# A change to a kernel

A Trainium2 kernel in raw Bass. Each change is traced through the code before it is run; then its result is given, and at the end why.

## The inputs

From the reference program:

~~~python
D_MODEL = 1024
BATCH = 1
SEQ = 1024
DEPTH = 1
DEC_BATCH = 8
DEC_SEQ = 8
PAST_LEN = 512
PAGE_SIZE = 128
DIFF_HEADS = 8
DIFF_HEAD_DIM = 64
DIFF_V_DIM = 2 * DIFF_HEAD_DIM
ROT_DIM = DIFF_HEAD_DIM // 4
ROPE_THETA = 500000.0
Q_BLOCK = 128
RET_HEADS = 4
RET_KEY_DIM = 256
RET_VALUE_DIM = 512
RET_THETA = 10000.0
RET_CHUNK = 128
FFN_HIDDEN = ((8 * D_MODEL // 3 + 255) // 256) * 256
NORM_EPS = 1e-5
NEG_INF = -1e30
DIFF_QK_W = DIFF_HEADS * 2 * DIFF_HEAD_DIM
DIFF_V_W = DIFF_HEADS * DIFF_V_DIM
RET_QK_W = RET_HEADS * RET_KEY_DIM
RET_V_W = RET_HEADS * RET_VALUE_DIM
IN_WIDTHS = (DIFF_QK_W, DIFF_QK_W, DIFF_V_W, RET_QK_W, RET_QK_W, RET_V_W, RET_V_W, D_MODEL, D_MODEL)
IN_W = sum(IN_WIDTHS)
kernel_name = "hybrid_diffattn_retention_decode_step"
F32 = jnp.float32
_drawn_inputs = setup_inputs
def setup_inputs(seed: int = 0) -> dict:
    key = jax.random.key(seed)
    ks = jax.random.split(key, 24)
    n_pages = PAST_LEN // PAGE_SIZE
    n_used = DEC_BATCH * n_pages
    n_phys = n_used + n_used // 4
    page_table = jax.random.permutation(ks[0], n_phys)[:n_used].reshape(DEC_BATCH, n_pages).astype(jnp.int32)
    def nrm(k, shape, scale):
        return scale * jax.random.normal(k, shape, F32)
    return {
        "x_prompt": nrm(ks[1], (BATCH, SEQ, D_MODEL), 1.0),
        "x_sample": nrm(ks[2], (DEC_BATCH, DEC_SEQ, D_MODEL), 1.0),
        "cache_k": nrm(ks[3], (DEPTH, n_phys, PAGE_SIZE, DIFF_HEADS, 2, DIFF_HEAD_DIM), 1.0),
        "cache_v": nrm(ks[4], (DEPTH, n_phys, PAGE_SIZE, DIFF_HEADS, DIFF_V_DIM), 1.0),
        "state_ret": nrm(ks[5], (DEPTH, DEC_BATCH, RET_HEADS, RET_KEY_DIM, RET_VALUE_DIM), 0.5),
        "page_table": page_table,
        "norm_mix_g": 1.0 + nrm(ks[6], (DEPTH, D_MODEL), 0.02),
        "w_in": nrm(ks[7], (DEPTH, D_MODEL, IN_W), D_MODEL ** -0.5),
        "b_gate": nrm(ks[8], (DEPTH, 2 * D_MODEL), 0.02),
        "lambda_q1": nrm(ks[9], (DEPTH, DIFF_HEAD_DIM), 0.1),
        "lambda_k1": nrm(ks[10], (DEPTH, DIFF_HEAD_DIM), 0.1),
        "lambda_q2": nrm(ks[11], (DEPTH, DIFF_HEAD_DIM), 0.1),
        "lambda_k2": nrm(ks[12], (DEPTH, DIFF_HEAD_DIM), 0.1),
        "subln_g": 1.0 + nrm(ks[13], (DEPTH, DIFF_V_DIM), 0.02),
        "w_pa": nrm(ks[14], (DEPTH, DIFF_V_W, D_MODEL), DIFF_V_W ** -0.5),
        "w_pb": nrm(ks[15], (DEPTH, RET_V_W, D_MODEL), RET_V_W ** -0.5),
        "w_o": nrm(ks[16], (DEPTH, D_MODEL, D_MODEL), D_MODEL ** -0.5),
        "norm_ffn_g": 1.0 + nrm(ks[17], (DEPTH, D_MODEL), 0.02),
        "w_gu": nrm(ks[18], (DEPTH, D_MODEL, 2 * FFN_HIDDEN), D_MODEL ** -0.5),
        "w_down": nrm(ks[19], (DEPTH, FFN_HIDDEN, D_MODEL), FFN_HIDDEN ** -0.5),
        "norm_final_g": 1.0 + nrm(ks[20], (D_MODEL,), 0.02),
    }
def setup_inputs(seed=0):
    import zlib
    import numpy as np
    out = dict(_drawn_inputs(seed))
    spreads = {}
    factors = {'b_gate': 8.0,
     'lambda_q1': 8.0,
     'lambda_k1': 8.0,
     'subln_g': 6.538,
     'norm_ffn_g': 4.284,
     'norm_final_g': 2.957}
    for name, (base, spread) in spreads.items():
        noise = np.random.default_rng([zlib.crc32(name.encode()), seed]).standard_normal(out[name].shape)
        drawn = base * np.exp(spread * noise) if base else spread * noise
        out[name] = __import__('jax').numpy.asarray(drawn.astype(out[name].dtype))
    for name, factor in factors.items():
        out[name] = (out[name] * factor).astype(out[name].dtype)
    return out
~~~

## The kernel

This version passes the check below. Parts that the changes do not touch are left out, as marked.

~~~python
import math
from contextlib import ExitStack
import numpy as np
import concourse.bass as bass
from concourse import mybir
F = mybir.dt.float32
R = mybir.dt.float32r
I32 = mybir.dt.int32
BF = mybir.dt.bfloat16
ALU = mybir.AluOpType
ACT = mybir.ActivationFunctionType
AX = mybir.AxisListType
D = 1024
TP = 1024
DB, DS = 8, 8
TS = DB * DS
T = TP + TS
# ... lines 18 to 24 left out
RH, RK, RV = 4, 256, 512
CH = 128
NC = TP // CH
# ... lines 28 to 38 left out
QA, KA, VA, QR, KR, VR = 0, 1024, 2048, 3072, 4096, 5120
PW = N_TM * WN
# ... lines 41 to 100 left out
        self.i, self.per, self.at = i, per, self.n
# ... lines 102 to 112 left out
def hybrid_layer(nc, x_prompt, x_sample, cache_k, cache_v, state_ret, page_table, norm_mix_g, w_in, b_gate,
# ... lines 114 to 120 left out
    proj = nc.dram_tensor("proj", [T, PW], F).ap()
# ... lines 122 to 172 left out
    psum = ctx.enter_context(nc.psum_tensor("psum", [128, 8, 512], F))
# ... lines 174 to 198 left out
    def w_source(w):
# ... lines 200 to 203 left out
        if w < W_O:
            half, n = divmod(w - W_PB, 2)
# ... lines 206 to 208 left out
        chunk, n = divmod(w - W_DN, 2)
        k0 = sum(DOWN_K[:chunk])
        return w_down[0].rearrange("(k p) n -> p k n", p=128)[:, k0:k0 + DOWN_K[chunk], n * WN:(n + 1) * WN]
    def load_half(sp, src, h, nk=KD):
# ... lines 213 to 344 left out
        p, (full, free, bank) = rows(t), norm_banks[tag]
# ... lines 346 to 432 left out
    def sp_project(sp):
# ... lines 434 to 453 left out
        def store(i, j, t, n_roped, n_raw):
# ... lines 455 to 460 left out
            sp.dma_start(proj[t * 128:t * 128 + rows(t), bass.ds(col, WN)],
# ... lines 462 to 699 left out
    def att_rows(half, col):
        h, c = divmod(half, 2)
        return proj[c * HALF:(c + 1) * HALF, col + h * 128:col + (h + 1) * 128].rearrange("(b p) d -> p b d", p=128)
# ... lines 703 to 711 left out
    def sp_vr_attention(sp):
        def store_unit(u):
# ... lines 714 to 718 left out
            sp.dma_start(proj[t * 128:t * 128 + rows(t), VR + j * WN:VR + (j + 1) * WN],
                         edge[0:rows(t), u % 3 * WN:(u % 3 + 1) * WN]).then_inc(stored[u % 3], 16)
        def store_half(half):
            h, c = divmod(half, 2)
            sp.wait_ge(a_ready, half + 1)
            sp.dma_start(a_t[h * 128:(h + 1) * 128, c * HALF:(c + 1) * HALF], a_out[half % 2]).then_inc(a_stored[half % 2], 16)
        def copy_rows(n):
# ... lines 726 to 731 left out
            sp.dma_start(out, proj[t * 128:t * 128 + rows(t), col:col + D]).then_inc(copied, 16)
# ... lines 733 to 737 left out
        for n in range(STEPS):
            h, j = divmod(n, NQ)
# ... lines 740 to 791 left out
    def pe_vr_attention(pe):
# ... lines 793 to 796 left out
        def scores(n):
            h, qb = divmod(n, NQ)
# ... lines 799 to 824 left out
        def values(n):
            h, qb = divmod(n, NQ)
# ... lines 827 to 1039 left out
    s_prob = acc1[:, 5632:5632 + PAST + DS]
# ... lines 1041 to 1048 left out
    v_own = gain[0:DS, 0:D]
# ... lines 1050 to 1076 left out
    class Beside:
# ... lines 1078 to 1080 left out
        def to(self, kg):
            while self.at is not None and self.at < kg:
                self.at = next(self.steps, None)
# ... lines 1084 to 1127 left out
    def sp_load_decode(sp):
        for s in range(3):
            sp.wait_ge(stored[s], 16 * (1 + 4 * NT // 3))
        for x, col in ((q_new, QA), (k_new, KA)):
            sp.dma_start(x, proj[TP:T, col:col + D]).then_inc(new_loaded, 16)
# ... lines 1133 to 1138 left out
    def sp_kr_decode(sp):
        def store_unit(u):
            w, t = W_KR + u // NT, u % NT
            sp.wait_ge(roped, 4 * NT + 2 + u + 1)
            sp.dma_start(proj[t * 128:t * 128 + rows(t), w * WN:(w + 1) * WN],
                         edge[0:rows(t), u % 3 * WN:(u % 3 + 1) * WN]).then_inc(stored[u % 3], 16)
        def load_own(s):
            sp.dma_start(v_own, proj[TP + DS * s:TP + DS * (s + 1), VA:VA + D]).then_inc(vo_loaded, 16)
# ... lines 1147 to 1157 left out
        beside = Beside(unit_steps())
        numbers = first_pages
        for s in range(DB):
# ... lines 1161 to 1168 left out
            for p in range(NPG):
                beside.to(at + 5 * p + 2)
# ... lines 1171 to 1174 left out
            beside.to(at + 29)
        beside.to(at + 30)
# ... lines 1177 to 1181 left out
        beside.to(math.inf)
        sp.wait_ge(s_out_t_full, DB)
        sp_load_v(sp, 1)
    def pe_kr_decode(pe):
# ... lines 1186 to 1210 left out
        def scores_new(s):
            for e in range(2):
                for j in range(4):
                    last = nc.tensor.matmul(psum[32 * j:32 * j + 32, SN, 0:DS], queries(4 * e + j),
                                            k_new_t[:, 4 * e + j, s * DS:(s + 1) * DS], start=e == 0, stop=e == 1)
            last.then_inc(s_full, 1)
        def weights(s):
            pe.wait_ge(s_comb_ready, s + 1)
            pe.wait_ge(s_mix_ready, s)
            for b in range(NPG + 1):
                m = 128 if b < NPG else DS
# ... lines 1222 to 1224 left out
        def outputs(s):
# ... lines 1226 to 1228 left out
            for p in range(NPG + 1):
                if p < NPG:
                    pe.wait_ge(pg_loaded[p], 16 * (2 * s + 2))
                for j in range(4):
# ... lines 1233 to 1236 left out
                    else:
                        last = nc.tensor.matmul(out, s_mix_t[0:DS, NPG, 16 * j:16 * j + 16], v_own[:, cols],
# ... lines 1239 to 1270 left out
    def act_kr_decode(act):
# ... lines 1272 to 1282 left out
        beside = Beside(unit_steps())
        for s in range(DB):
            at = dec_kg(s)
            for p in range(NPG):
                beside.to(at + 5 * p)
                page(s, p)
            beside.to(at + 22)
            act.wait_ge(s_max, s + 1)
            act.wait_ge(s_mix_full, s)
            nc.scalar.activation(s_prob, psum[:, ST:ST + 2, :].rearrange("p b n -> p (b n)")[:, 0:PAST + DS],
                                 ACT.Exp, bias=neg_max[0][:, 0:1], accum_out=sums[0][:, 0:1]).then_inc(s_exp, 1)
            beside.to(at + 25)
# ... lines 1295 to 1297 left out
            nc.scalar.copy(s_mix_t[0:DS, NPG, :], psum[0:DS, BM, NPG * TS:(NPG + 1) * TS]).then_inc(s_mix_ready, 1)
            beside.to(at + 29)
# ... lines 1300 to 1302 left out
        beside.to(math.inf)
    def dve_kr_decode(dve):
# ... lines 1305 to 1341 left out
        def widen(s):
            dve.wait_ge(s_full, s)
            for c in range(2):
                r = slice(c * DHD, (c + 1) * DHD)
                wide = q_wide[r, :].rearrange("p (e y) -> p e y", y=144)[:, :, 0:128].rearrange("p e (j x) -> p e j x", x=32)
                last = nc.vector.tensor_scalar(
                    wide[:, :, :, c * DS:(c + 1) * DS],
                    q_new_t[r, :, s * DS:(s + 1) * DS].rearrange("p (e j) t -> p e j t", j=4), DHD ** -0.5, None, ALU.mult)
            last.then_inc(wide_ready, 1)
        beside = Beside(unit_steps())
        widen(0)
        for s in range(DB):
            at = dec_kg(s)
            beside.to(at + 20)
            flat = psum[:, ST:ST + 2, :].rearrange("p b n -> p (b n)")
            dve.wait_ge(s_full, s + 1)
            dstep.done(nc.vector.tensor_tensor(flat[:, PAST:PAST + DS], flat[:, PAST:PAST + DS], comb[:, TS + 2:TS + 2 + DS],
                                               ALU.add))
            dstep.wait(dve)
            nc.vector.tensor_reduce(neg_max[0][:, 0:1], flat[:, 0:PAST + DS], AX.X, ALU.max, negate=True).then_inc(s_max, 1)
# ... lines 1362 to 1368 left out
            beside.to(at + 32)
            dve.wait_ge(s_out_t_full, s + 1)
            for e in range(2):
                last = nc.vector.tensor_scalar(
                    o_new.rearrange("p (j e) t -> p e j t", e=2)[:, e, :, s * DS:(s + 1) * DS],
                    psum[:, BQ, e * 136:e * 136 + 128].rearrange("p (j x) -> p j x", x=32)[:, :, 0:DS], 1.0, None,
# ... lines 1375 to 1380 left out
        beside.to(math.inf)
# ... lines 1382 to 1390 left out
    KT = RK // 128
    VT = RV // 128
    CHB = RH * NC
    BT, BO, BU, BR, BG, BN, BA = 0, 1, 2, 3, 4, 6, 7
# ... lines 1395 to 1397 left out
    assert LAG + BEAT * CHB == 24 * ROWS
# ... lines 1399 to 1405 left out
    n_state = [fm_view(128, KT, RV) for _ in range(4)]
    state = fm_view(128, KT, RV)
    r_rows = fm_view(128, RV)
    qk_t = fm_view(128, 2 * KT, 128)
    rv_in_at = fm_at[0]
    rv_in = fm_view(128, RV)
    own_v = fm_view(128, RV)
    rq_in, rk_in = fm_view(128, RK), fm_view(128, RK)
    nr_rows = fm_view(128, RV)
    nv_in = nr_rows[0:TS, :]
    rv_at = fm_at[0]
    fm_view(128, RV)
# ... lines 1418 to 1420 left out
    nqk_t = gain[:, 768:1024].rearrange("p (k n) -> p k n", n=TS)
# ... lines 1422 to 1430 left out
    rv_high, rv_low = (tail_r[:, KD * 128 + a:KD * 128 + a + RV] for a in (rv_at, rv_in_at))
    q_own = xs_flat[:, 256:512].rearrange("p (k b r) -> p k b r", k=KT, r=16)
    k_dec_high, k_dec_low = (tail_r[:, 512 + RK * s:512 + RK * (s + 1)] for s in range(2))
    SG0 = 2 * T
    own_k = edge[:, 2944:3200]
    n_decay = edge[0:TS, 3200:3200 + TS]
    r_sq = [o_square_sum[s][:, 0:1] for s in range(2)]
    nr_var = sums[0][:, 0:1]
    root_v, root_y, root_z, root_seed = (x[:, 0:1] for x in (o_var, o_rstd, o_newton, o_seed))
    rc_loaded = sem("rc_loaded")
    rv_loaded = sem("rv_loaded")
    own_k_loaded = sem("own_k_loaded")
    own_v_loaded = sem("own_v_loaded")
    gate_mul = sem("gate_mul")
    rd_loaded = [sem("rd_loaded0"), sem("rd_loaded1")]
    rg_loaded = sem("rg_loaded")
    rg_stored = sem("rg_stored")
    rt_full = sem("rt_full")
    rt_read = sem("rt_read")
    kv_split = sem("kv_split")
    qk_full = sem("qk_full")
    pt_ready = sem("pt_ready")
    upd_full = sem("upd_full")
    state_ready = sem("state_ready")
    ro_full = sem("ro_full")
    rsq_ready = sem("rsq_ready")
    rvar_ready = sem("rvar_ready")
    rnorm_ready = sem("rnorm_ready")
    rr_full = sem("rr_full")
    r_ready = sem("r_ready")
    state_stored = sem("state_stored")
    n_loaded = sem("n_loaded")
    ng_loaded = sem("ng_loaded")
    n_stored = sem("n_stored")
    ns_loaded = [sem(f"ns_loaded{s}") for s in range(4)]
    ns_stored = [sem(f"ns_stored{s}") for s in range(4)]
    nt_full = sem("nt_full")
    nt_read = sem("nt_read")
    nq_ready = sem("nq_ready")
    nqk_full = sem("nqk_full")
    np_ready = sem("np_ready")
    own_ready = sem("own_ready")
    nu_full = sem("nu_full")
    ns_ready = sem("ns_ready")
    nr_full = sem("nr_full")
    nr_read = sem("nr_read")
    nn_ready = sem("nn_ready")
    nrr_full = sem("nrr_full")
    n_ready = sem("n_ready")
    def gate_bank(q):
        return {3 * ROWS - 2: BA, 3 * ROWS - 1: BG}.get(q, BG + q % 2)
    def row_bank(c):
# ... lines 1483 to 1488 stand in the diff
    QUAD_AT = {}
    for g in range(2 * RH):
        mark = 24 * (4 * g + 1) + 14
        at = mark if g == 0 else chunk_kg(-(-(mark - 11 - LAG) // BEAT)) + 11
        QUAD_AT[at], QUAD_AT[at + 6] = 2 * g, 2 * g + 1
    STORE_AT = {at + 8 + 2 * j: (n // 2, j) for at, n in QUAD_AT.items() if n % 2 for j in range(4)}
    RELOAD_AT = {at + 9: (g + 1, j) for at, (g, j) in STORE_AT.items()}
    HIGH_AT = [3, 6, 15, 16, 18, 20, 22]
    LOW_AT = [5, 8, 17, 18, 20, 22, 23]
    LOAD_AT = {11: 3, 13: 4, 20: 5, 22: 6, 23: 7}
    def state_rows(x, i, b):
        return x[0, b, i, :, :].rearrange("(k p) e -> p k e", p=128)
    def gate_rows(x, i, n):
        return x[i * RV:(i + 1) * RV, n * 128:(n + 1) * 128].rearrange("(b e) n -> e b n", e=128)
    def sample_rows(x, i):
        return x[i * RV:(i + 1) * RV, TP:T].rearrange("(b e) n -> e b n", e=128)
    def sp_load_qk_inputs(sp, i):
        sp.wait_ge(ns_ready, 2 * DB * i)
        for x, col in ((nq_in, QR), (nk_in, KR)):
            sp.dma_start(x, proj[TP:T, i * RK + col:(i + 1) * RK + col]).then_inc(n_loaded, 16)
    def sp_load_inputs(sp, i):
        sp.dma_start(n_decay, c_ret_new[i]).then_inc(n_loaded, 16)
        sp.dma_start(n_qdec, c_ret_qdec[i]).then_inc(n_loaded, 16)
    def sp_load_own_rows(sp, i):
        sp.wait_ge(nrr_full, i)
        sp.dma_start(nv_in, proj[TP:T, i * RV + VR:(i + 1) * RV + VR]).then_inc(n_loaded, 16)
    def sp_gates(sp):
        def wait_gates(i):
            for s in range(2):
                sp.wait_ge(gate_stored[s], 16 * (1 + 2 * (i + 1)))
        def load_state(g, j):
            if g >= 1:
                sp.wait_ge(ns_stored[j], 16 * g)
            if g < 2 * RH:
                sp.dma_start(n_state[j], state_rows(state_ret, g // 2, g % 2 * 4 + j)).then_inc(ns_loaded[j], 16)
        def store_state(g, j):
            sp.wait_ge(ns_ready, 8 * g + 4 + j + 1)
            sp.dma_start(state_rows(ret_sample, g // 2, g % 2 * 4 + j), n_state[j]).then_inc(ns_stored[j], 16)
        def store_gate(row):
            s = row % 2
            sp.wait_ge(gate_ready, row + 1)
            sp.dma_start(gates[row * 128:(row + 1) * 128, :], edge[:, s * T:(s + 1) * T]).then_inc(gate_stored[s], 16)
        def load_decay(i):
            if i >= 2:
                sp.wait_ge(rnorm_ready, NC * (i - 1))
                sp.wait_ge(state_ready, 2 * NC * (i - 1))
                sp.wait_ge(ns_ready, 2 * DB * (i - 1))
            sp.dma_start(decay[i % 2], c_ret[i]).then_inc(rd_loaded[i % 2], 16)
        def load_chunk(c):
            if c >= 1:
                sp.wait_ge(rt_full, c)
                sp.wait_ge(kv_split, 4 * c - 2)
# ... lines 1541 to 1550 stand in the diff
        def load_own_keys(g):
            if g == 0:
                sp.wait_ge(bank_full, G_FM)
            sp.wait_ge(own_ready, g + 1)
            sp.wait_ge(nu_full, 8 * g)
            for j in range(4):
                sp.dma_start(own_k[32 * j:32 * j + DS, :], own_rows(g, j, RK, KR)).then_inc(own_k_loaded, 16)
        def load_own_values(g):
            sp.wait_ge(nu_full, 8 * g)
            for j in range(4):
                sp.dma_start(own_v[32 * j:32 * j + DS, :], own_rows(g, j, RV, VR)).then_inc(own_v_loaded, 16)
        def store_rows(c):
            sp.wait_ge(r_ready, c + 1)
            sp.dma_start(gate_rows(r_t, c // NC, c % NC), r_gate).then_inc(rg_stored, 16)
        def load_gate(c):
            sp.wait_ge(rg_stored, 16 * c)
            if c % NC == 0:
                wait_gates(c // NC)
            sp.dma_start(r_gate, gate_rows(gates, c // NC, c % NC)).then_inc(rg_loaded, 16)
        def gate_steps():
            for row in range(ROWS):
                g, r = divmod(row, 4)
                i = row // 8
                for x in range(24):
                    yield 24 * row + x
                    if x == 5 and row:
                        store_gate(row - 1)
                    if x == 16 and r == 1:
                        load_w(sp, W_FM + row // 4 + 2)
                    if (row, x) == (0, 9):
                        load_own_keys(0)
                    if 24 * row + x in STORE_AT:
                        store_state(*STORE_AT[24 * row + x])
                    if 24 * row + x in RELOAD_AT:
                        load_state(*RELOAD_AT[24 * row + x])
                    if (r, x) == (3, 1) and g + 1 < 2 * RH:
                        load_own_keys(g + 1)
                        load_own_values(g + 1)
                    if row % 8 == 5 and x == 9:
                        sp.wait_ge(n_stored, 16 * i)
                        wait_gates(i)
                        sp.dma_start(nr_gate, sample_rows(gates, i)).then_inc(ng_loaded, 16)
                    if row % 8 == 7 and x == 3 and i + 1 < RH:
                        sp_load_qk_inputs(sp, i + 1)
                        sp_load_inputs(sp, i + 1)
                    if row % 8 == 7 and x == 9 and i + 1 < RH:
                        sp_load_own_rows(sp, i + 1)
                    if row % 8 == 7 and x == 11:
                        sp.wait_ge(n_ready, i + 1)
                        sp.dma_start(sample_rows(r_t, i), nr_gate).then_inc(n_stored, 16)
                    if (row, x) == (ROWS - 2, 23):
                        sp.wait_ge(s_a_stored, 16)
                        for j in range(3):
                            sp.wait_ge(ns_stored[j], 16 * 2 * RH)
                        sp_refill(sp, 0, 0)
                        sp_refill(sp, 0, 1)
                    if (row, x) == (ROWS - 1, 9):
                        sp.wait_ge(ns_stored[3], 16 * 2 * RH)
                        sp_refill(sp, 0, 2)
                    if row == ROWS - 1 and x in LOAD_AT:
                        sp_refill(sp, 0, LOAD_AT[x])
            yield 24 * ROWS + 5
            sp.wait_ge(upd_full, 2 * CHB)
            sp.dma_start(edge[:, SG:SG + T], gates[G_A:G_A + 128, :]).then_inc(sg_loaded, 16)
            store_gate(ROWS - 1)
        for s in range(2):
            sp.sem_inc(gate_stored[s], 16)
        sp.wait_ge(a_ready, 2 * DH)
        for j in range(4):
            load_state(0, j)
# ... lines 1621 to 1627 stand in the diff
        beside = Beside(gate_steps())
        beside.to(LAG + 2)
        load_chunk(1)
        for c in range(CHB):
            at = chunk_kg(c)
# ... lines 1633 to 1641 stand in the diff
            if c % NC == NC - 1:
                sp.wait_ge(state_ready, 2 * c + 2)
                sp.dma_start(ret_prompt[0, 0, c // NC, :, :].rearrange("(k p) e -> p k e", p=128), state).then_inc(
                    state_stored, 16)
            beside.to(at + 16)
            if c + 2 < CHB:
                load_chunk(c + 2)
            if c % NC == 2 and 2 <= c // NC + 1 < RH:
                load_decay(c // NC + 1)
        beside.to(math.inf)
        store_rows(CHB - 1)
        sp.wait_ge(rg_stored, 16 * CHB)
        sp.wait_ge(state_stored, 16 * RH)
        sp.wait_ge(n_stored, 16 * RH)
        for s in range(2):
            sp.wait_ge(gate_stored[s], 16 * (1 + ROWS // 2))
    def pe_gates(pe):
        issued = {"inner": 0, "rows": 0, "quads": 0}
        def sample_piece(row, x):
            g, r = divmod(row, 4)
            i, m = divmod(row, 8)
            if (m, x) == (0, 12):
                pe.wait_ge(n_loaded, 80 * (i + 1) if i else 32)
                pe.wait_ge(n_ready, i)
                for src, a in ((nq_in, 0), (nk_in, KT)):
                    for b in range(KT):
                        last = nc.tensor.transpose(psum[:, BN, (a + b) * TS:(a + b + 1) * TS],
                                                   src[:, b * 128:(b + 1) * 128], ident[0:TS, 0:TS])
                last.then_inc(nt_full, 1)
# ... lines 1671 to 1677 stand in the diff
                pe.wait_ge(ns_ready, 8 * g)
                if m == 1:
                    pe.wait_ge(np_ready, i + 1)
                    pe.wait_ge(nq_ready, i + 1)
                    nc.tensor.matmul(psum[:, BA, :], np_t, nv_in, start=True, stop=False)
                for j in range(4):
                    pe.wait_ge(ns_loaded[j], 16 * (g + 1))
                for b in range(KT):
                    for j in range(4):
                        last = nc.tensor.matmul(psum[32 * j:32 * j + 16, BA, :], q_own[:, b, g % 2 * 4 + j, :],
                                                n_state[j][:, b, :], start=m == 5 and b == 0, stop=b == KT - 1)
                last.then_inc(nr_full, 1)
            if 24 * row + x in QUAD_AT:
                quad = QUAD_AT[24 * row + x]
                of, b = divmod(quad, 2)
                if b == 0:
                    pe.wait_ge(own_ready, of + 2)
                    pe.wait_ge(own_v_loaded, 64 * (of + 1))
                    pe.wait_ge(nr_read, 3 * (of // 2) + (3 if of % 2 else 1))
                pe.wait_ge(rnorm_ready, issued["inner"])
                pe.wait_ge(r_ready, issued["rows"])
                pe.wait_ge(ns_ready, 4 * quad)
                for q, bank in enumerate(QUAD_BANKS):
                    nc.tensor.matmul(psum[:, bank, :], own_k[32 * q:32 * q + DS, b * 128:(b + 1) * 128],
                                     own_v[32 * q:32 * q + DS, :], start=True, stop=True,
                                     tile_position=(32 * q, 0)).then_inc(nu_full, 1)
                issued["quads"] += 1
            if (m, x) == (7, 4):
                pe.wait_ge(nn_ready, i + 1)
                pe.wait_ge(ns_ready, 2 * DB * (i + 1))
                for v in range(VT):
                    last = nc.tensor.transpose(psum[:, BN, v * 128:(v + 1) * 128], nr_rows[:, v * 128:(v + 1) * 128],
                                               ident[:, :])
                last.then_inc(nrr_full, 1)
        def last_row():
            row = ROWS - 1
            w, m, s = W_FM + row // 4, row % 4, row // 4 % 2
            for k in range(KD):
                for c, (a, width) in enumerate(CHUNKS):
                    q = 3 * row + c
                    if k == 0 and c == 1:
                        pe.wait_ge(ns_ready, 2 * DB * RH)
                    elif k == 0:
                        pe.wait_ge(bank_free, RING + G_FM + gate_holder(q) + 1)
                    sample_piece(row, 3 * k + c)
                    for n, (wt, x) in enumerate(((w_h, xt_h1), (w_h, xt_l1), (w_l, xt_h1))):
                        last = nc.tensor.matmul(psum[:, gate_bank(q), 0:width], wt[s][:, k, m * 128:(m + 1) * 128],
                                                x[:, k, a:a + width], start=k == 0 and n == 0, stop=k == KD - 1 and n == 2)
                    if k == KD - 1:
                        last.then_inc(bank_full, 1)
                    elif c == 2:
                        last.then_inc(xt_free, 1)
                    yield
        def gate_groups():
            for q in range(3 * ROWS - 3):
                row, c = divmod(q, 3)
                w, m, s, (a, width) = W_FM + row // 4, row % 4, row // 4 % 2, CHUNKS[c]
                if q == 0:
# ... lines 1736 to 1755 left out
        def transposes(c):
            pe.wait_ge(rc_loaded, 32 * (c + 1))
            pe.wait_ge(pt_ready, c)
            for x, a in ((rq_in, 0), (rk_in, KT)):
                for k in range(KT):
# ... lines 1761 to 1763 left out
        def products(c):
            pe.wait_ge(rt_read, c + 1)
            for k in range(KT):
                last = nc.tensor.matmul(psum[:, BT, 0:128], qk_t[:, KT + k, :], qk_t[:, k, :], start=k == 0,
                                        stop=k == KT - 1)
            last.then_inc(qk_full, 1)
        def update(c, k):
# ... lines 1771 to 1774 left out
            last.then_inc(upd_full, 1)
        def inner(c):
# ... lines 1777 to 1780 left out
            for n, (weights, values) in enumerate(((p_high, rv_high), (p_low, rv_high), (p_high, rv_low))):
                last = nc.tensor.matmul(psum[:, BO, :], weights, values, start=n == 0, stop=c % NC == 0 and n == 2)
            if c % NC == 0:
                last.then_inc(ro_full, 1)
        def across(c):
            for k in range(KT):
                last = nc.tensor.matmul(psum[:, BO, :], qk_t[:, k, :], state[:, k, :], start=False, stop=k == KT - 1)
            last.then_inc(ro_full, 1)
        def rows_out(c):
# ... lines 1790 to 1793 left out
            if c == CHB - 1:
# ... lines 1795 to 1807 left out
        for c in range(CHB):
# ... lines 1809 to 1813 left out
            if c % NC:
# ... lines 1815 to 1818 left out
            if c + 1 < CHB:
                transposes(c + 1)
            gate(4)
            if c + 1 < CHB:
                products(c + 1)
            gate(7)
        rows_out(CHB - 1)
        pe.wait_ge(state_ready, 2 * CHB)
    def act_gates(act):
        def sample_piece(row, x):
            g, r = divmod(row, 4)
            i, m = divmod(row, 8)
            if (m, x) == (0, 14):
                act.wait_ge(nt_full, i + 1)
# ... lines 1833 to 1835 left out
                nc.scalar.copy(nqk_t, psum[:, BN, 0:2 * KT * TS].rearrange("p (k n) -> p k n", n=TS)).then_inc(nt_read, 1)
# ... lines 1837 to 1843 left out
                nc.scalar.copy(nr_rows, psum[:, BA, :]).then_inc(nr_read, 1)
            if (m, x) == (5, 11):
                act.wait_ge(nr_read, 3 * i + 2)
                nc.scalar.activation(psum[:, BA, :], nr_rows, ACT.Square, accum_out=nr_var).then_inc(nr_read, 1)
        def unit(q):
            row, c = divmod(q, 3)
            a, width = CHUNKS[c]
            act.wait_ge(bank_full, G_FM + q + 1)
            if row < 16:
                if c == 0:
                    act.wait_ge(gate_stored[row % 2], 16 * (row // 2 + 1))
                if q >= 2:
                    act.wait_ge(gate_mul, q - 1)
                nc.scalar.activation(edge[:, SG0 + 384 * (q % 2):SG0 + 384 * (q % 2) + width],
                                     psum[:, gate_bank(q), 0:width], ACT.Sigmoid)
                nc.scalar.copy(edge[:, row % 2 * T + a:row % 2 * T + a + width],
                               psum[:, gate_bank(q), 0:width]).then_inc(sg_ready, 1)
                act.wait_ge(sg_ready, q + 1)
                act.sem_inc(bank_free, 1)
            else:
                if c == 0:
                    act.wait_ge(gate_stored[row % 2], 16 * (row // 2 + 1))
                    if row == 16:
                        act.wait_ge(gate_mul, 48)
                        act.wait_ge(const_loaded, 48)
                nc.scalar.activation(edge[:, row % 2 * T + a:row % 2 * T + a + width], psum[:, gate_bank(q), 0:width],
                                     ACT.Sigmoid, bias=bias[:, row - 16:row - 15]).then_inc(bank_free, 1)
                if c == 2:
                    act.wait_ge(bank_free, RING + G_FM + q + 1)
                    act.sem_inc(gate_ready, 1)
        def gate_steps():
            for row in range(ROWS):
                for x in range(24):
                    yield 24 * row + x
                    if x % 8 == 0 and (row or x) and (row < ROWS - 1 or x == 0):
                        unit(3 * row + x // 8 - 1)
                    sample_piece(row, x)
                    if row == ROWS - 1 and x in HIGH_AT:
                        act_refill(act, 0, HIGH_AT.index(x))
            yield 24 * ROWS
            for c in range(3):
                unit(3 * ROWS - 3 + c)
            act_refill(act, 0, KD - 1)
        beside = Beside(gate_steps())
        def chunk_t(c):
            act.wait_ge(rt_full, c + 1)
            act.wait_ge(ro_full, c)
            nc.scalar.copy(qk_t, psum[:, BT, :].rearrange("p (k n) -> p k n", n=128)).then_inc(rt_read, 1)
        def chunk_decay(c):
            i = c // NC
            act.wait_ge(rd_loaded[i % 2], 16 * (i // 2 + 1))
# ... lines 1895 to 1900 stand in the diff
            nc.scalar.copy(rv_high, rv_in).then_inc(kv_split, 1)
        beside.to(LAG - 7)
        chunk_t(0)
        chunk_decay(0)
        beside.to(LAG - 3)
        values_high(0)
        for c in range(CHB):
            at = chunk_kg(c)
            beside.to(at + 4)
            act.wait_ge(ro_full, c + 1)
            act.wait_ge(rr_full, c)
            act.wait_ge(rvar_ready, c - 1 if c else 0)
            nc.scalar.activation(r_rows, psum[:, BO, :], ACT.Square, scale=decay[c // NC % 2][:, 128:129],
# ... lines 1914 to 1919 stand in the diff
                beside.to(at + 13)
                values_high(c + 1)
        beside.to(math.inf)
    def dve_root(dve, z, seed):
        v, y = root_v, root_y
        dstep.wait(dve)
        dstep.done(nc.vector.tensor_scalar(seed, v.bitcast(I32), 1, None, ALU.logical_shift_right))
        dstep.wait(dve)
        dstep.done(nc.vector.tensor_scalar(y.bitcast(I32), seed, -1.0, float(0x5f3759df), ALU.mult, ALU.add))
        dstep.wait(dve)
        for c in (-3.0, -12.0, -768.0):
            dstep.done(nc.vector.scalar_tensor_tensor(z, y, v, y, ALU.mult, ALU.mult))
            dstep.wait(dve)
            dstep.done(nc.vector.scalar_tensor_tensor(y, z, c, y, ALU.add, ALU.mult))
            dstep.wait(dve)
        dstep.done(nc.vector.tensor_scalar(y, y, -1.0 / 8192.0, None, ALU.mult))
        dstep.wait(dve)
    def dve_gates(dve):
        def sample_piece(row, x):
# ... lines 1939 to 1952 stand in the diff
                dve.wait_ge(nqk_full, i + 1)
                dve.wait_ge(nq_ready, i + 1)
                dstep.done(nc.vector.memset(np_t, 0.0))
                dstep.wait(dve)
# ... lines 1957 to 1963 stand in the diff
                quad = QUAD_AT[24 * row + x - 1]
                of, b = divmod(quad, 2)
                dve.wait_ge(rd_loaded[of // 2 % 2], 16 * (of // 4 + 1))
                dve.wait_ge(nr_full, of + 1)
                for q, bank in enumerate(QUAD_BANKS):
                    dve.wait_ge(nu_full, 4 * quad + q + 1)
                    s = n_state[q][:, b, :]
                    nc.vector.scalar_tensor_tensor(s, s, decay[of // 2 % 2][:, 131:132], psum[:, bank, :], ALU.mult,
                                                   ALU.add).then_inc(ns_ready, 1)
            if (m, x) == (5, 9):
# ... lines 1974 to 1980 stand in the diff
                nc.vector.tensor_scalar(nr_rows, nr_rows, root_y, None, ALU.mult).then_inc(nn_ready, 1)
                dve.wait_ge(nn_ready, i + 1)
            if (m, x) == (7, 6):
                dve.wait_ge(nrr_full, i + 1)
                dve.wait_ge(ng_loaded, 16 * (i + 1))
                turned = psum[:, BN, :].rearrange("p (v j r) -> p v j r", v=VT, r=32)
                for h in range(2):
                    rows_h = nr_gate[:, :, 32 * h:32 * h + 32].rearrange("p v (j t) -> p v j t", t=DS)
                    last = nc.vector.tensor_tensor(rows_h, turned[:, :, :, 8 * h:8 * h + 8], rows_h, ALU.mult)
                last.then_inc(n_ready, 1)
        def unit(q):
            row, c = divmod(q, 3)
            a, width = CHUNKS[c]
            raw = edge[:, row % 2 * T + a:row % 2 * T + a + width]
            dve.wait_ge(sg_ready, q + 1)
            nc.vector.tensor_tensor(raw, raw, edge[:, SG0 + 384 * (q % 2):SG0 + 384 * (q % 2) + width],
                                    ALU.mult).then_inc(gate_mul, 1)
            if c == 2:
                dve.wait_ge(gate_mul, q + 1)
                dve.sem_inc(gate_ready, 1)
        def gate_steps():
            for row in range(ROWS):
                for x in range(24):
                    yield 24 * row + x
                    if x % 8 == 0 and 0 < 3 * row + x // 8 <= 48:
                        unit(3 * row + x // 8 - 1)
                    sample_piece(row, x)
                    if row == ROWS - 1 and x in LOW_AT:
                        dve_refill(dve, 0, LOW_AT.index(x))
        dve.wait_ge(a_ready, 2 * DH)
        dve.wait_ge(bank_full, G_FM)
        for s in range(2):
            dve.wait_ge(a_stored[s], 16 * DH)
        dstep.done(nc.vector.memset(q_own, 0.0))
        nc.vector.memset(own_k, 0.0).then_inc(own_ready, 1)
        dstep.wait(dve)
        beside = Beside(gate_steps())
        def between(c):
            i = c // NC
            dve.wait_ge(rd_loaded[i % 2], 16 * (i // 2 + 1))
            dve.wait_ge(qk_full, c + 1)
            dve.wait_ge(ro_full, c)
            dstep.done(nc.vector.tensor_tensor(p_t, psum[:, BT, 0:128], decay[i % 2][:, 0:128], ALU.mult))
            dstep.done(nc.vector.tensor_tensor(p_high, psum[:, BT, 0:128], decay[i % 2][:, 0:128], ALU.mult))
            dstep.wait(dve)
            nc.vector.tensor_tensor(p_low, p_t, p_high.bitcast(F), ALU.subtract).then_inc(pt_ready, 1)
        def keys_low(c):
            i = c // NC
            dve.wait_ge(kv_split, 4 * c + 1)
            nc.vector.scalar_tensor_tensor(k_dec_low, rk_in, decay[i % 2][:, 129:130], k_dec_high.bitcast(F), ALU.mult,
                                           ALU.subtract).then_inc(kv_split, 1)
        def values_low(c):
            dve.wait_ge(kv_split, 4 * c + 3)
            nc.vector.tensor_tensor(rv_low, rv_in, rv_high.bitcast(F), ALU.subtract).then_inc(kv_split, 1)
        def new_state(c, k):
            i, n = divmod(c, NC)
            dve.wait_ge(upd_full, 2 * c + k + 1)
            dve.wait_ge(ro_full, c + 1)
            if n == 0:
                dve.wait_ge(state_stored, 16 * i)
                last = nc.vector.tensor_copy(state[:, k, :], psum[:, BU, :])
            else:
                last = nc.vector.scalar_tensor_tensor(state[:, k, :], state[:, k, :], decay[i % 2][:, 130:131],
                                                      psum[:, BU, :], ALU.mult, ALU.add)
            last.then_inc(state_ready, 1)
        def gated(c):
            dve.wait_ge(rr_full, c + 1)
            dve.wait_ge(rg_loaded, 16 * (c + 1))
            slot = r_gate.rearrange("p b n -> p (b n)")
            nc.vector.tensor_tensor(slot, psum[:, row_bank(c), :], slot, ALU.mult).then_inc(r_ready, 1)
        def normalise(c):
            dve.wait_ge(rsq_ready, c + 1)
            dstep.done(nc.vector.tensor_scalar(root_v, r_sq[c % 2], 1.0 / RV, EPS, ALU.mult, ALU.add))
            z, seed = psum[:, BR, 0:1], psum[:, BR, 1:2]
            dve_root(dve, z, seed.bitcast(I32))
            dve.sem_inc(rvar_ready, 1)
            nc.vector.tensor_scalar(r_rows, psum[:, BO, :], decay[c // NC % 2][:, 128:129], root_y, ALU.mult,
                                    ALU.mult).then_inc(rnorm_ready, 1)
        beside.to(LAG - 5)
        keys_low(0)
        beside.to(LAG - 3)
        between(0)
        beside.to(LAG - 2)
        values_low(0)
        for c in range(CHB):
            at = chunk_kg(c)
            beside.to(at + 4)
# ... lines 2068 to 2074 stand in the diff
            if c + 1 < CHB:
                beside.to(at + 11)
                keys_low(c + 1)
                beside.to(at + 14)
                values_low(c + 1)
                beside.to(at + 16)
                between(c + 1)
        beside.to(math.inf)
        gated(CHB - 1)
        dve_refill(dve, 0, KD - 1)
    def xin(n, width):
        if n < NT:
            return gain[:, 0:width] if n % 2 == 0 else edge[:, T:T + width]
        return edge[:, 0:width] if n % 2 else edge[:, T:T + width]
    h_keep = nc.dram_tensor("h_keep", [T, D], F).ap()
    READ_BY = {"A11": "c11", "S2": "u2", "A12": "c11", "S3": "u3", "S1": "u4", "A22": "c21", "S4": "c12"}
    def fast_no(n, name):
        return 7 * (n - FRONT) + OPERANDS[False].index(name)
    s1_sum, s2_sum = (gain[:, 512 * i:512 * (i + 1)].rearrange("p (k n) -> p k n", n=128) for i in range(2))
    part_a, part_b = edge[:, 0:HT], edge[:, HT:T]
    def part_c(n):
        return edge[:, T * (1 + n % 2):T * (1 + n % 2) + HT]
    def part_d(n):
        return edge[:, T * (1 + n % 2) + HT:T * (2 + n % 2)]
    def halves(x):
        return x.rearrange("p (c n) -> p c n", c=2)
    def both(n, name):
        bank = 2 * (fast_no(n, name) % 4)
        return psum[:, bank:bank + 2, 0:HC]
    def op_h(o):
        return w_h[0][:, o % SLOTS, :].rearrange("p (k n) -> p k n", n=128)
    def op_l(o):
        return w_l[0][:, o % SLOTS, :].rearrange("p (k n) -> p k n", n=128)
    def op_source(n, name):
        if name in ("S1", "S2"):
            return s1_sum if name == "S1" else s2_sum
        up, h = {"A11": (0, 0), "A12": (0, 1), "A21": (1, 0), "A22": (1, 1), "S3": (1, 0), "S4": (0, 1)}[name]
        return stage[h][:, :, 256 * up + 128 * (n % 2):256 * up + 128 * (n % 2) + 128]
    def t_piece(t, k, low):
        i = 4 * (t - 1) + k
        if low:
            return tail_r[:, 2 * HT + HT * i:2 * HT + HT * (i + 1)]
        if i >= 14:
            return tail_r[:, HT * (i - 14):HT * (i - 13)]
        x = (w_h if i < 7 else w_l)[1][:, :, :].rearrange("p k n -> p (k n)")
        return x[:, HT * (i % 7):HT * (i % 7 + 1)]
    def t_sum(t, k):
        i = 4 * (t - 1) + k
        return tail_f[:, 2 * HT + HT * i:2 * HT + HT * (i + 1)]
    def x_piece(name, k, low):
        if name[0] == "T":
            return t_piece(int(name[1]), k, low)
# ... lines 2127 to 2280 left out
    def pe_finish(pe):
# ... lines 2282 to 2313 left out
        def product(n, name, x):
            o, no = operand(n, name), fast_no(n, name)
            if no >= 4:
                m, j = divmod(no - 4, 7)
# ... lines 2318 to 2377 left out
        for w in range(W_DN, N_W):
            c, n = divmod(w - W_DN, 2)
# ... lines 2380 to 2387 left out
    def act_finish(act):
# ... lines 2389 to 2472 left out
        for w in range(W_DN, N_W):
            c, n = divmod(w - W_DN, 2)
# ... lines 2475 to 2489 left out
    def dve_finish(dve):
# ... lines 2491 to 2657 left out
        for w in range(W_DN, N_W):
            c, n = divmod(w - W_DN, 2)
# ... lines 2660 to 2700 left out
def tables():
    f = np.float32
    pos = np.concatenate([np.arange(TP), np.tile(np.arange(DS) + PAST, DB)]).astype(f)
# ... lines 2704 to 2718 left out
    tok = i % DS
    new = np.arange(TS)
    comb = (np.arange(TS)[None, :] == ((i // 32 + i % 32 // 16 * 4) * DS + tok)[:, None]).astype(f)
    own = np.where(np.arange(DS)[None, :] <= tok[:, None], 0.0, NEG)
    comb = np.concatenate([comb, (i // DS % 2 == 0)[:, None], (i // DS % 2 == 1)[:, None], own], 1).astype(f)
# ... lines 2724 to 2729 left out
    nrel = new[None, :] % DS - new[:, None] % DS
    same = new[None, :] // DS == new[:, None] // DS
    for h in range(RH):
# ... lines 2733 to 2736 left out
        ret[h, :, 131] = np.exp(DS * lg[h])
        ret[h, :, 132] = np.exp((DS - 1 - i % DS) * lg[h]) * k_scale
        ret_new[h, :, 0:TS] = np.where(same & (nrel >= 0), np.exp(lg[h] * np.maximum(nrel, 0)), 0) * k_scale
        qdec[h] = np.exp((new % DS + 1) * lg[h])[None, :]
# ... lines 2741 to 2746 left out
_OUTS = [(1, TP, D), (DB, DS, D), (1, 1, TP, DH, 2, DHD), (1, 1, TP, DH, DV), (1, 1, RH, RK, RV),
         (1, DB, DS, DH, 2, DHD), (1, DB, DS, DH, DV), (1, DB, RH, RK, RV)]
# ... lines 2749 to 2762 left out
~~~

## The check

Each version is built for the chip and then run in the instruction-level simulator with its race detector on. The run must end, and the outputs must be finite and agree with the reference within bounds. A version can fail by a data race, a semaphore race, a deadlock, NaN or inf, wrong values, a read of memory that it has not written, or a refusal by the build. The simulator fills memory that was never written with NaN and refuses most reads of bytes that still belong to an earlier tile. The race detector takes semaphore waits and drains, with what follows from them, as order. Queue order serves between TensorE's matmuls and transposes, except in the row-tile case below; on another engine it does not order a compute instruction's write after an earlier compute instruction's read, whatever the distance. It also counts as data races, when nothing orders them, two engines on one PSUM bank and 32-partition quadrant, reads included; two matmuls from different row tiles of one tiling mode into one bank and quadrant; and two Pool instructions in which different Q7 cores both read or both write the same 16 partitions, the cores being counted from each operand's start partition. A wait on an engine's compute instruction covers its earlier compute instructions. Most reads of SBUF or PSUM bytes last written under another tensor's name are refused, padding included.

## Change 1, to the kernel above

~~~diff
--- before.py
+++ after.py
@@ -1483,6 +1483,7 @@
         return BN if c == CHB - 1 else BR
     def gate_holder(q):
         return max(v for v in range(3 * ROWS - 3) if gate_bank(v) == gate_bank(q))
+    NQK = 2 * KT * TS
     def chunk_kg(c):
         return LAG + BEAT * c
     QUAD_BANKS = (BO, BR, BN, BA)
@@ -1541,10 +1542,8 @@
             i, n = divmod(c, NC)
             for x, col in ((rq_in, QR), (rk_in, KR)):
                 sp.dma_start(x, proj[n * 128:(n + 1) * 128, i * RK + col:(i + 1) * RK + col]).then_inc(rc_loaded, 16)
-        def load_values(c):
-            sp.wait_ge(upd_full, 2 * c)
-            i, n = divmod(c, NC)
-            sp.dma_start(rv_in, proj[n * 128:(n + 1) * 128, i * RV + VR:(i + 1) * RV + VR]).then_inc(rv_loaded, 16)
+        def load_first_values():
+            sp.dma_start(rv_in, proj[0:128, VR:RV + VR]).then_inc(rv_loaded, 16)
         def own_rows(g, j, width, col):
             row = TP + 32 * (g % 2) + DS * j
             return proj[row:row + DS, g // 2 * width + col:(g // 2 + 1) * width + col]
@@ -1621,7 +1620,7 @@
         load_decay(0)
         load_decay(1)
         load_chunk(0)
-        load_values(0)
+        load_first_values()
         load_own_values(0)
         for s in range(2):
             sp.wait_ge(a_stored[s], 16 * DH)
@@ -1633,9 +1632,6 @@
             beside.to(at + 6)
             if c:
                 store_rows(c - 1)
-            beside.to(at + 10)
-            if c + 1 < CHB:
-                load_values(c + 1)
             beside.to(at + 12)
             load_gate(c)
             beside.to(at + 14)
@@ -1671,7 +1667,7 @@
             if (m, x) == (0, 17):
                 pe.wait_ge(nt_read, i + 1)
                 for b in range(KT):
-                    last = nc.tensor.matmul(psum[0:TS, BN, 0:TS], nqk_t[:, KT + b, :], nqk_t[:, b, :], start=b == 0,
+                    last = nc.tensor.matmul(psum[0:TS, BN, NQK:NQK + TS], nqk_t[:, KT + b, :], nqk_t[:, b, :], start=b == 0,
                                             stop=b == KT - 1)
                 last.then_inc(nqk_full, 1)
             if (r, x) == (1, 6):
@@ -1895,6 +1891,10 @@
             act.wait_ge(rc_loaded, 32 * (c + 1))
             act.wait_ge(upd_full, 2 * c)
             nc.scalar.activation(k_dec_high, rk_in, ACT.Copy, scale=decay[i % 2][:, 129:130]).then_inc(kv_split, 1)
+        def load_values(c):
+            act.wait_ge(upd_full, 2 * c)
+            i, n = divmod(c, NC)
+            nc.scalar.dma_start(rv_in, proj[n * 128:(n + 1) * 128, i * RV + VR:(i + 1) * RV + VR]).then_inc(rv_loaded, 16)
         def values_high(c):
             act.wait_ge(rv_loaded, 16 * (c + 1))
             act.wait_ge(kv_split, 4 * c + 2)
@@ -1914,6 +1914,7 @@
                                  accum_out=r_sq[c % 2]).then_inc(rsq_ready, 1)
             if c + 1 < CHB:
                 beside.to(at + 9)
+                load_values(c + 1)
                 chunk_decay(c + 1)
                 beside.to(at + 11)
                 chunk_t(c + 1)
@@ -1939,14 +1940,14 @@
             g, r = divmod(row, 4)
             i, m = divmod(row, 8)
             if (m, x) == (0, 16):
-                dve.wait_ge(nt_read, i + 1)
+                dve.wait_ge(nt_full, i + 1)
                 dve.wait_ge(n_loaded, 80 * (i + 1))
                 dve.wait_ge(nr_full, 2 * i)
                 for b in range(KT):
                     for h in range(2):
                         last = nc.vector.tensor_tensor(
                             q_own[:, b, 4 * h:4 * h + 4, 8 * h:8 * h + 8],
-                            nqk_t[:, b, 32 * h:32 * h + 32].rearrange("p (j t) -> p j t", t=DS),
+                            psum[:, BN, b * TS + 32 * h:b * TS + 32 * h + 32].rearrange("p (j t) -> p j t", t=DS),
                             n_qdec[:, 32 * h:32 * h + 32].rearrange("p (j t) -> p j t", t=DS), ALU.mult)
                 last.then_inc(nq_ready, 1)
             if (m, x) == (0, 20):
@@ -1957,7 +1958,7 @@
                 for h in range(2):
                     last = nc.vector.tensor_tensor(
                         np_t.rearrange("p (j r) -> p j r", r=32)[:, :, 8 * h:8 * h + 8],
-                        psum[0:TS, BN, 32 * h:32 * h + 32].rearrange("p (j t) -> p j t", t=DS),
+                        psum[0:TS, BN, NQK + 32 * h:NQK + 32 * h + 32].rearrange("p (j t) -> p j t", t=DS),
                         n_decay[:, 32 * h:32 * h + 32].rearrange("p (j t) -> p j t", t=DS), ALU.mult)
                 last.then_inc(np_ready, 1)
             if 24 * row + x - 1 in QUAD_AT:
@@ -1974,7 +1975,7 @@
                 dve.wait_ge(nr_full, 2 * (i + 1))
                 dve.wait_ge(nr_read, 3 * i + 1)
                 nc.vector.tensor_tensor(nr_rows, nr_rows, psum[:, BA, :], ALU.add).then_inc(nr_read, 1)
-            if (m, x) == (5, 15):
+            if (m, x) == (5, 19):
                 dve.wait_ge(nr_read, 3 * i + 3)
                 dstep.done(nc.vector.tensor_scalar(root_v, nr_var, 1.0 / RV, EPS, ALU.mult, ALU.add))
                 dve_root(dve, root_z, root_seed)
@@ -2068,7 +2069,7 @@
             if c:
                 gated(c - 1)
             new_state(c, 0)
-            beside.to(at + 7)
+            beside.to(at + 6 if at % 8 == 2 else at + 7)
             normalise(c)
             beside.to(at + 9)
             new_state(c, 1)
~~~

### Trace

1. The diff, hunk by hunk:
   - `NQK = 2 * KT * TS`: KT = 256 // 128 = 2 and TS = 64, so NQK = 256.
   - SP's `load_values(c)` becomes `load_first_values()`, chunk 0 only, and the `beside.to(at + 10)` load is removed.
   - PE (0, 17): the q·k product moves from columns 0:64 of bank BN (6) to 256:320.
   - ACT gains `load_values(c)`, a DMA into `rv_in`, called before `chunk_decay(c + 1)`.
   - DVE (0, 16): waits `nt_full` in place of `nt_read`, and reads `psum[:, BN, ...]` in place of `nqk_t`.
   - DVE (0, 20): reads BN at 256:320.
   - DVE: the sample root moves from (5, 15) to (5, 19).
   - DVE: `normalise(c)` moves to at + 6 when `at % 8 == 2`.

2. Column bounds. `NQK + TS` = 320 of 512, inside one 2 KiB bank. The transposes fill 0:256 of BN. The product has start=True at b == 0, which clears written-bits across the bank but keeps data, as the Trainium skill's PSUM page says. Columns 0:256 stay readable, and the second matmul adds at 256:320, whose bits the first has set. The reader at (0, 20) uses `NQK + 32 * h`, which gives 256:288 and 288:320. The addresses agree.

3. Operand legality at DVE (0, 16). One input is PSUM, `psum[:, BN, b * TS + 32 * h : ...]`, and the other is SBUF `n_qdec`. One PSUM input is legal for VectorE. For b = 0, h = 1 it reads columns 32:64; for b = 1, h = 1 it reads 96:128. These are the query transposes (a = 0), the same values that ACT copies to `nqk_t[:, 0:2]`. The values agree.

4. Does anything keep DVE's new reads of BN apart from ACT's read of BN? ACT at (0, 14) runs `nc.scalar.copy(nqk_t, psum[:, BN, ...])` and increments `nt_read`. DVE now waits `nt_full`, i + 1, which PE's transposes raise, so the direct edge is gone.
   - i = 0, row 0: DVE's step x = 16 first calls `unit(3 * 0 + 2 - 1)` = unit(1), because 0 < 2 <= 48. That waits `sg_ready` >= 2. ACT raises the second count in its own unit(1), at its x = 16, after its x = 14 copy. A wait on an engine's compute instruction covers its earlier compute instructions, so this trip is ordered by accident.
   - i = 1, row 8: 3 * 8 + 2 = 26 <= 48, so unit(25) waits `sg_ready` >= 26 and covers the copy too.
   - i = 2, row 16: 48 + 2 = 50 > 48, so no unit runs at x = 16. The last one, unit(47), belongs to x = 0, before ACT's copy at x = 14. The printed sample waits are `nt_full` >= 3, `n_loaded` >= 240 and `nr_full` >= 4, none from that copy.

5. Could chunk work supply the missing edge at i = 2? The values of LAG and BEAT are left out; the assert and CHB = 32 admit, for example, BEAT = 23 and LAG = 32 if ROWS is 32. Chunk 15 then has at = 377. DVE's last wait directly on ACT there is `values_low(16)` at 391, fed by ACT's step at 390. ACT's copy is at 24 * 16 + 14 = 398, and DVE's read is at 400, before chunk 16's work at 404. No edge appears. The ACT lines left out after `act.wait_ge(nt_full, i + 1)` cannot hold a wait on this DVE product, since the earlier version made DVE wait for ACT's copy and would have deadlocked. With those constants, ACT and DVE read the same bank and quadrants unordered.

6. Does PE's write into BN at (0, 17) follow DVE's new read of it? PE's lines are complete in the diff: `pe.wait_ge(nt_read, i + 1)`, then `matmul(psum[0:TS, BN, NQK:NQK + TS], ...)`. `nt_read` comes from ACT's copy. DVE signals its reads through `nq_ready`, which PE waits for only at (1, 6), one row later. Before the change DVE read SBUF here, so PE needed no such wait.

7. Trip i = 0 by hand. PE's transposes into bank 6 raise `nt_full` to 1. ACT copies and raises `nt_read` to 1. PE may then write bank 6, partitions 0:64, columns 256:320. DVE, once `nt_full` is 1, `sg_ready` is 2 and `n_loaded` is 80, reads bank 6 on partitions 0:127. The disjoint columns do not help: the PSUM page makes the unit bank × quadrant, and quadrants 0 and 1 are shared.

8. Could PE be ordered after DVE by another path at row 0? PE's gate groups wait for `bank_free`, which ACT raises after `sg_ready`. ACT's unit waits `gate_mul` >= q - 1, which for q = 2 is 1, an earlier DVE product than the BN reads. Nothing there reaches DVE's four reads. In the other direction, DVE waits for `nqk_full` only at (0, 20), after its reads. The pair is unordered both ways on the first trip. Middle trip i = 1 has the same two lines, `nt_read` >= 2 on PE and `nq_ready` raised by DVE and unread until (1, 6).

9. `rv_in` on the ACT queue. `load_values(c + 1)` waits `upd_full` >= 2 * (c + 1), the count the removed SP version used. `chunk_decay(c + 1)` makes the same wait immediately after, so no new blocking condition arises. `rv_loaded` is 16 after the first load, and c = 31 brings it to 512, matching `values_high(31)`. PE's operand waits in `update` are left out, but the count protecting the buffer is unchanged.

10. Timing moves. (5, 19) still precedes PE's `nn_ready` wait at (7, 4) and stays after ACT's (5, 11). `normalise` at at + 6 needs `rsq_ready`, raised by ACT at at + 4. Both are later or earlier on one DVE queue with their semaphores intact, and no cycle shows.

11. Weighing. The PE write against DVE's reads of bank 6 at row 0 comes first and depends on no hidden constant. The ACT and DVE reads at row 16 are a second instance of the same class. Values are probably right in simulation, but the race detector should report the unordered pair on bank 6. The forecast is a data race.

Verdict before the run: it fails with a data race (chance of passing: 3 in 100).

### Result

The version failed with a data race.

~~~text
PsumBankConflict: PSUM bank conflict (core 0): DVE READ(psum) and the earlier PE WRITE(psum) both use PSUM bank 6, partitions 0-31, and nothing orders them: the earlier instruction is PE instruction #4810 and engine DVE is only synchronized with PE instructions through #4805.
Prior Instruction I-8892 :  PE Matmult out=[dt.float32@psum_set+3328:[[4096, 64], [1, 64]]] in=[dt.float32@gain_set+832:[[1088, 128], [1, 64]], dt.float32@gain_set+960:[[1088, 128], [1, 64]]] start_tensor_calc=False stop_tensor_calc=True tile_size=(128, 64) tile_position=(0, 0)  update:S[nqk_full]++1
Current Instruction I-25291 : DVE TensorTensor wait:S[nr_full]>=0 out=[dt.float32@xs_flat_set+256:[[1024, 128], [16, 4], [1, 8]]] in=[dt.float32@psum_set+3072:[[4096, 128], [1, 32]], dt.float32@gain_set+1024:[[1088, 128], [1, 32]]] op=AluOpType.mult 
~~~

## Trying a fix

Steps 6 to 8 found this fault: PE #4810 writes `psum_set+3328` and raises `nqk_full`, unordered with DVE's read at 3072 while `nr_full` >= 0. PE needs `nq_ready`. Step 4's ACT-DVE reads are the same slip; DVE must again wait `nt_read`, since the reverse wait would deadlock.

~~~diff
--- before.py
+++ after.py
@@ -1667,4 +1667,5 @@
             if (m, x) == (0, 17):
                 pe.wait_ge(nt_read, i + 1)
+                pe.wait_ge(nq_ready, i + 1)
                 for b in range(KT):
                     last = nc.tensor.matmul(psum[0:TS, BN, NQK:NQK + TS], nqk_t[:, KT + b, :], nqk_t[:, b, :], start=b == 0,
@@ -1941,5 +1942,5 @@
             i, m = divmod(row, 8)
             if (m, x) == (0, 16):
-                dve.wait_ge(nt_full, i + 1)
+                dve.wait_ge(nt_read, i + 1)
                 dve.wait_ge(n_loaded, 80 * (i + 1))
                 dve.wait_ge(nr_full, 2 * i)
~~~

Bank 6 now passes from PE's transposes to ACT's copy, to DVE's four products, to PE's product, on every trip. DVE still reads PSUM directly. The new risk is a deadlock: PE at x = 17 waits for DVE at x = 16, whose inputs likely come from earlier PE steps. The left-out chunk schedule, the load on ACT's queue and the earlier `normalise` could still hide a fault, but their printed waits look sufficient. Chance of passing: 80 in 100.

The patched version passed the check.

The run confirms that the patched version ends with right values and no reported race or deadlock; it was not run on a chip. The patch cures the fault. It gives up PE's product running beside DVE's reads, and any freedom of DVE to read before ACT's copy is done; by step 4, trips 0 and 1 had no such freedom. PE's `nq_ready` wait at (1, 6) is now redundant. The forecast guessed at the left-out chunk schedule. No run tested either wait alone.

## Why change 1 failed

The deciding rule is the check's, and that of the Trainium skill's PSUM page: two engines on one bank and 32-partition quadrant need an order between them, whatever the columns, and two reads count as well. In the passing kernel DVE read SBUF `nqk_t` at (0, 16), so PE's `nt_read` wait was enough to protect the product's write.

On a chip, accesses that overlap in time raise `PSUM_COLLISION`, status 1004, and colliding reads mostly return wrong data, by the same page. Whether they would overlap here is not run.

The trace in hindsight. Steps 6 to 8 decided it, and the message confirms both the pair and the first trip. Step 8's words "unread until (1, 6)" hold for PE only: DVE itself waits for `nq_ready` at (0, 20), which does not order PE's product. The counts recompute: NQK = 256, unit(1) at row 0, last unit(47) at row 16, x = 0, and 16 × 32 = 512 for `rv_loaded`.

Step 5 rested on supposed values of LAG and BEAT, which are left out. The ACT against DVE pair at i = 2 that it named is therefore likely but shown by no run; the patched version does not have it, since DVE waits for `nt_read` again. The failing result did not by itself settle the `rv_in` load or the timing moves, but those lines stay in the patched version, which passed.

To carry over. When a change makes an engine read PSUM directly instead of an SBUF copy of it, check that the next writer of that bank and quadrant is ordered after the new reader's read, directly or through other waits, and not only after the copy, and that the new reader is ordered with the copying engine's read; other columns of the bank give no protection.
